# A change to a kernel

A Trainium2 kernel in Tile for eight cores. Each change is traced through the code before it is run; then its result is given, and at the end why.

## The inputs

From the reference program:

~~~python
D_MODEL = 1024
BATCH = 1
SEQ = 512
DEPTH = 2
DEC_BATCH = 1
DEC_SEQ = 512
PAST_LEN = 128
N_MIXERS = 2
N_A_LAYERS = (DEPTH + 1) // 2
N_B_LAYERS = DEPTH // 2
HEAD_DIM = 64
DILATION_PAIRS = ((128, 1), (512, 4), (2048, 16))
N_GROUPS_A = len(DILATION_PAIRS)
HEADS_PER_GROUP = 4
N_HEADS_A = N_GROUPS_A * HEADS_PER_GROUP
ATTN_WIDTH = N_HEADS_A * HEAD_DIM
CHUNK = 128
GATE_WIDTH = D_MODEL
N_SPATIAL_GROUPS = 8
SPATIAL_GROUP_WIDTH = GATE_WIDTH // N_SPATIAL_GROUPS
D_FF = 2816
CONV_WIDTH = 3
EPS = 1e-6
NEG_INF = -1e30
kernel_name = 'hybrid_dilated_attn_chunk_gmlp_encoder'
_drawn_inputs = setup_float32
def setup_float32(seed: int = 0) -> dict:
    key = jax.random.key(0)
    ks = jax.random.split(key, 18)
    f32 = jnp.float32
    def nrm(k, shape, scale):
        return jax.random.normal(k, shape, f32) * scale
    def gain(k, shape):
        return 1.0 + 0.02 * jax.random.normal(k, shape, f32)
    return {
        'x_prompt': nrm(ks[0], (BATCH, SEQ, D_MODEL), 1.0),
        'x_sample': nrm(ks[1], (DEC_BATCH, DEC_SEQ, D_MODEL), 1.0),
        'attn_norm_g': gain(ks[2], (N_A_LAYERS, D_MODEL)),
        'attn_w_qkv': nrm(ks[3], (N_A_LAYERS, D_MODEL, 3 * ATTN_WIDTH), D_MODEL ** -0.5),
        'attn_q_norm_g': gain(ks[4], (N_A_LAYERS, HEAD_DIM)),
        'attn_k_norm_g': gain(ks[5], (N_A_LAYERS, HEAD_DIM)),
        'attn_w_o': nrm(ks[6], (N_A_LAYERS, ATTN_WIDTH, D_MODEL), ATTN_WIDTH ** -0.5),
        'gmlp_norm_g': gain(ks[7], (N_B_LAYERS, D_MODEL)),
        'gmlp_w_in': nrm(ks[8], (N_B_LAYERS, D_MODEL, 2 * GATE_WIDTH), D_MODEL ** -0.5),
        'gmlp_v_norm_g': gain(ks[9], (N_B_LAYERS, GATE_WIDTH)),
        'gmlp_w_spatial': nrm(ks[10], (N_B_LAYERS, N_SPATIAL_GROUPS, CHUNK, CHUNK), CHUNK ** -0.5),
        'gmlp_b_spatial': gain(ks[11], (N_B_LAYERS, N_SPATIAL_GROUPS, CHUNK)),
        'gmlp_w_out': nrm(ks[12], (N_B_LAYERS, GATE_WIDTH, D_MODEL), GATE_WIDTH ** -0.5),
        'ffn_norm_g': gain(ks[13], (DEPTH, D_MODEL)),
        'ffn_w_up': nrm(ks[14], (DEPTH, D_MODEL, 2 * D_FF), D_MODEL ** -0.5),
        'ffn_conv_w': nrm(ks[15], (DEPTH, CONV_WIDTH, 2 * D_FF), CONV_WIDTH ** -0.5),
        'ffn_conv_b': nrm(ks[16], (DEPTH, 2 * D_FF), 0.02),
        'ffn_w_down': nrm(ks[17], (DEPTH, D_FF, D_MODEL), D_FF ** -0.5),
    }
def setup_float32(seed=0):
    import zlib
    import numpy as np
    out = dict(_drawn_inputs(seed))
    spreads = {}
    factors = {'attn_norm_g': 8.0,
     'attn_q_norm_g': 8.0,
     'attn_k_norm_g': 8.0,
     'gmlp_norm_g': 3.43,
     'gmlp_v_norm_g': 24.827,
     'gmlp_b_spatial': 24.855,
     'ffn_conv_b': 11.968,
     'ffn_norm_g': 8.0}
    for name, (base, spread) in spreads.items():
        noise = np.random.default_rng([zlib.crc32(name.encode()), seed]).standard_normal(out[name].shape)
        drawn = base * np.exp(spread * noise) if base else spread * noise
        out[name] = __import__('jax').numpy.asarray(drawn.astype(out[name].dtype))
    for name, factor in factors.items():
        out[name] = (out[name] * factor).astype(out[name].dtype)
    return out
def setup_inputs():
    return {k: jnp.asarray(v).astype(jnp.bfloat16) for k, v in setup_float32(0).items()}
~~~

## The kernel

This version passes the check below. Parts that the changes do not touch are left out, as marked.

~~~python
import ml_dtypes
import numpy as np
from concourse import bass, mybir
from concourse.kernels.custom_comms.operand import DstId, remote_transfer
from concourse.libnrt import (
    TRN2_NUM_CORES_PER_NODE as NODE,
    PhysicalAddress,
    get_dma_mask_from_physical,
    logical_to_physical_core_id,
)
BF = mybir.dt.bfloat16
F32 = mybir.dt.float32
F16 = mybir.dt.float16
OP = mybir.AluOpType
AF = mybir.ActivationFunctionType
ENG = mybir.EngineType
AX = mybir.AxisListType
EPS = 1e-6
PHYS = [[logical_to_physical_core_id(lg, nid, trn_type="TRN2") for lg in range(NODE)] for nid in range(2)]
def input_shard_spec():
    return {"ffn_w_down": (None, "hbm", None)}
def _tables():
# ... lines 23 to 36 left out
    ident = np.eye(128, dtype=np.float32)
    cst = np.concatenate([ident, nd], axis=1).astype(ml_dtypes.bfloat16)
    return cst, sl
def kernel(tc, ins, outs):
    nc = tc.nc
    PE, ACT, DVE, POOL, SP = nc.tensor, nc.scalar, nc.vector, nc.gpsimd, nc.sync
# ... lines 43 to 45 left out
    pid = SP.partition_id()
    hh = pid & 1
    head = pid & 3
# ... lines 49 to 51 left out
    with ExitStack() as es:
# ... lines 53 to 56 left out
        def T(shape, dt=BF, name=None, bufs=None, pool=None, tag=None):
            kw = {}
            if bufs is not None:
                kw["bufs"] = bufs
            if tag is not None:
                kw["tag"] = tag
            return (pool or sb).tile(list(shape), dt, name=name, **kw)
        def P1(shape, dt=F32, name="p1"):
            return ps_[0].tile(list(shape), dt, name=name, tag="b1", bufs=p1n[0])
        def warm(n):
            pt = ps_[0].tile([128, 4, 128], F32, name="pwm", tag="wm", bufs=1)
            for _ in range(n):
                PE.matmul(pt[:], ones32[:], ones32[:].unsqueeze(1).to_broadcast([128, 4, 128]), start=True, stop=True)
        def P2(shape, dt=F32, name="p2"):
            return ps_[0].tile(list(shape), dt, name=name, tag="b2", bufs=2)
# ... lines 72 to 78 left out
        finR = T([128, 2, 8, 512], name="finR")
        cst = T([128, 10 * 128], name="cst")
        ident = cst[:, 0:128]
        nd = cst[:, 128:]
        ident16 = T([128, 128], F16, name="ident16")
        ones32 = T([128, 128], name="ones32")
        ones1 = T([128, 1], name="ones1")
        mhalf = T([128, 24], F32, name="mhalf")
        wsT = T([128, 4, 128], name="wsT")
        gv = T([128, 512], name="gv")
        gcol = T([128, 4, 8], F32, name="gcol")
        qkcol = T([128, 2], F32, name="qkcol")
        bscol = T([128, 4], F32, name="bscol")
        ccol = [T([128, 4, 2, 11], F32, name=f"ccol{l}") for l in range(2)]
        x2T = T([128, 8, 256], name="x2T")
        sems = {}
        NS = 24
        cc = es.enter_context(
            tc.collective(
                replica_groups=[list(range(8))],
                shared_outs=[oT[:], finR[:]]
                + [t[:] for t in rcv0 + rcvg + rcvv + rcvf + halo],
                sems=NS,
            )
        )
        free_sems = list(cc.sems)
        def arms(engines=(ENG.Pool,)):
            for arm in tc.SwitchCoreId(list(engines), n=2 * NODE):
                phys = PHYS[arm.node_id_4 & 1]
                lg = arm.logical
                yield arm, lg % 8, lg - lg % 8, phys
        def xfer(arm, phys, base, dst_rank, src, dst, sem, engines=None):
            pd = phys[base + dst_rank]
            pa = PhysicalAddress.from_phys(pd)
            m = get_dma_mask_from_physical(arm.pa.phys, pd)
            if engines is not None:
                m &= engines
            return remote_transfer(
                dst_ids=[DstId(rid=pa.rid, pnc=pa.pnc)],
                dma_engine_mask=m,
                remote_sem=sem.sem,
                src=src,
                dst=dst,
            )
        def send_pair(dst, src):
            sem = free_sems.pop(0)
            for arm, r, base, phys in arms():
                cc.remote_dma_fused([xfer(arm, phys, base, r ^ 1, src, dst, sem)])
            return sem
        order = tc.manual_schedule(engines={ENG.PE, ENG.Activation, ENG.DVE, ENG.Pool, ENG.SP})
        es.enter_context(order)
        ap_ = ExitStack()
        at = ap_.enter_context(tc.sbuf_pool(name="at", bufs=1))
        lp = [at]
        xn = T([128, 4, 1024], name="xn", pool=at)
        wqk = T([128, 8, 6, 64], name="wqk", pool=at)
        wvr = T([128, 8, 3, 64], name="wvr", pool=at)
        wgq = T([128, 8, 384], F16, name="wgq", pool=at)
        wgv = T([128, 8, 192], F16, name="wgv", pool=at)
        wo = T([128, 2, 3, 1024], name="wo", pool=at)
        xT = T([128, 8, 512], name="xT", pool=at)
        xown = T([128, 8, 256], name="xown", pool=at)
        grow = T([8, 4, 128], name="grow", pool=at)
        qkrow = T([2, 64], name="qkrow", pool=at)
        ACT.dma_start(out=cst[:, 0:128], in_=cst_d[:, 0:128])
        with tc.If(pid < 4) as cnd:
            for b in range(4):
                SP.dma_start(out=xn[:, b], in_=ins["x_prompt"][0].rearrange("(p b) d -> p b d", b=4)[:, b])
        with cnd.Else():
            for b in range(4):
                SP.dma_start(out=xn[:, b], in_=ins["x_sample"][0].rearrange("(p b) d -> p b d", b=4)[:, b])
        ACT.dma_start(out=grow[:, 0], in_=ins["attn_norm_g"][0].rearrange("(k p) -> k p", p=128))
        slope = T([128, 3], F32, name="slope", pool=at)
        SP.dma_start(out=slope[:], in_=sl_d[bass.ds(head, 1)][0])
        wq_v = ins["attn_w_qkv"][0].rearrange("(k p) (s i d) -> p k s i d", p=128, i=4, d=64)
        for k in range(8):
            SP.dma_start(out=wqk[:, k], in_=wq_v[:, k, 0:6, bass.ds(head, 1), :])
        for j, nm in enumerate(("attn_q_norm_g", "attn_k_norm_g")):
            ACT.dma_start(out=qkrow[j : j + 1, :], in_=ins[nm][0:1, :])
        for k in range(8):
            SP.dma_start(out=wvr[:, k], in_=wq_v[:, k, 6:9, bass.ds(head, 1), :])
        SP.dma_start(out=cst[:, 128:], in_=cst_d[:, 128:])
        SP.dma_start(out=grow[:, 1], in_=ins["gmlp_norm_g"][0].rearrange("(k p) -> k p", p=128))
        SP.dma_start(out=grow[:, 2:4], in_=ins["ffn_norm_g"].rearrange("l (k p) -> k l p", p=128))
        bsrow = T([4, 128], name="bsrow", pool=at)
        SP.dma_start(out=bsrow[:], in_=ins["gmlp_b_spatial"][0][bass.ds(hh * 4, 4), :])
        crow = [T([11, 4, 2, 128], name=f"crow{l}", pool=at) for l in range(2)]
        for l in range(2):
            for t in range(3):
                cv = ins["ffn_conv_w"][l, t].rearrange("(s e m c) -> m s e c", s=2, e=2, m=11)
                SP.dma_start(out=crow[l][:, t], in_=cv[:, :, bass.ds(hh, 1), :])
            cv = ins["ffn_conv_b"][l].rearrange("(s e m c) -> m s e c", s=2, e=2, m=11)
            SP.dma_start(out=crow[l][:, 3], in_=cv[:, :, bass.ds(hh, 1), :])
        wo_v = ins["attn_w_o"][0].rearrange("(g j r) d -> r j g d", g=3, j=2)
        for j in range(2):
            for g in range(3):
                SP.dma_start(out=wo[:, j, g], in_=wo_v[:, j, g])
        GROUPS = [(0, 2), (2, 2), (4, 2), (6, 2), (8, 2), (10, 1)]
        def load_up_group(l, gi, gate=None):
            v = ins["ffn_w_up"][l].rearrange("(k p) (s f) -> p k s f", p=128, s=2)
            m0, n = GROUPS[gi]
            pairt = []
            for s in range(2):
                w = T([128, 8, n * 128], name=f"wup{l}_{m0}_{s}", tag="wup", bufs=12)
                if gate is not None:
                    gate.memset(w[:, 0:8:4, 0:1], 0.0)
                for k0 in (0, 4):
                    SP.dma_start(out=w[:, k0 : k0 + 4], in_=v[:, k0 : k0 + 4, s, bass.ds(hh * 1408 + m0 * 128, n * 128)])
                pairt.append(w)
            return pairt
        wup0 = [load_up_group(0, 0), load_up_group(0, 1)]
        DVE.memset(ones32[:], 32.0)
# ... lines 191 to 196 left out
        ACT.activation(dummy[:], dummy[:], AF.Exp)
        warm(12)
        ssx = T([128, 4], F32, name="ssx", pool=at)
        qn = [T([128, 6, 64], F16, name=f"qn{b}", pool=at) for b in range(4)]
        vn_ = [T([128, 192], name=f"v{b}", pool=at) for b in range(4)]
        qkT = T([64, 2, 3, 4, 128], F16, name="qkT", pool=at)
        s6s = [T([128, 6], F32, name=f"s6{b}", pool=at) for b in range(4)]
        pws = [T([128, 6], F32, name=f"pws{b}", pool=at) for b in range(4)]
        ee = T([128, 4], F32, name="ee", pool=at)
        vx = T([128, 4], F32, name="vx", pool=at)
        vpw = T([128, 4], F32, name="vpw", pool=at)
        xTv = xT[:].rearrange("p k (u b) -> p k b u", b=4)
        def x_transpose(b):
            for hf in range(2):
                pt = (P1, P2)[hf]([128, 4, 128], BF, name=f"pxT{b}{hf}")
                for k in range(4):
                    PE.transpose(pt[:, k], xn[:, b, (4 * hf + k) * 128 : (4 * hf + k + 1) * 128], ident)
                if hf == 0:
                    DVE.tensor_copy(xTv[:, 0:4, b], pt[:])
                else:
                    ACT.copy(xTv[:, 4:8, b], pt[:])
        def x_square(b):
            jk = xown[:, 4 * (b // 2) : 4 * (b // 2) + 4].rearrange("p a t -> p (a t)")
            ACT.activation(jk, xn[:, b], AF.Square, accum_out=ssx[:, b : b + 1])
        def col_transpose(dst, row, n):
            pt = P1([128, 8], BF, name="pcol")
            cols = row.shape[1]
            PE.transpose(pt[:cols, :n], row, ident[:n, :n])
            DVE.tensor_copy(dst, pt[:cols, :n])
        pq = [None] * 4
        def qk_mm(bs):
            for b in bs:
                pq[b] = P1([128, 6, 64], name=f"pqk{b}") if b < 3 else ps_[0].tile([128, 6, 64], F32, name="pqk3", tag="wm", bufs=1)
            for k in range(8):
                for b in bs:
                    PE.matmul(pq[b][:].rearrange("p a d -> p (a d)"), xTv[:, k, b], wgq[:, k], start=(k == 0), stop=(k == 7))
        def qk_stat(b):
            sq = T([128, 6, 64], F32, name=f"sqq{b}", pool=at, tag="sqq", bufs=2)
            ACT.activation(sq[:], pq[b][:], AF.Square)
            DVE.tensor_scalar(ee[:, b : b + 1], ssx[:, b : b + 1], 64 * EPS / 1024, 64 * EPS * EPS, op0=OP.mult, op1=OP.add)
            DVE.tensor_reduce(s6s[b][:], sq[:], AX.X, OP.add)
            DVE.tensor_scalar(s6s[b][:], s6s[b][:], ee[:, b : b + 1], None, op0=OP.add)
        def qk_pow(b, t=None):
            c = slice(0, 6) if t is None else slice(3 * t, 3 * t + 3)
            POOL.tensor_tensor(pws[b][:, c], s6s[b][:, c], mhalf[:, c], op=OP.pow)
        qraw = [None] * 4
        qr_t = T([128, 4, 3, 64], F32, name="qr_t", tag="x13")
        def q_raw(b):
            qraw[b] = qr_t[:, b - 1]
            ACT.copy(qraw[b], pq[b][:, 0:3])
        def qk_norm(b, t=None):
            c = slice(0, 6) if t is None else slice(3 * t, 3 * t + 3)
            n = c.stop - c.start
            src = qraw[b] if t == 0 and qraw[b] is not None else pq[b][:, c]
            DVE.tensor_tensor(qn[b][:, c], src, pws[b][:, c].unsqueeze(2).to_broadcast([128, n, 64]), op=OP.mult)
        pvv = [None, None]
        def v_mm(b):
            if b % 2 == 0:
                pvv[b // 2] = P1([128, 2, 192], name=f"pvv{b}") if b == 0 else ps_[0].tile([128, 2, 192], F32, name="pvv2", tag="wm", bufs=1)
            for k in range(8):
                PE.matmul(pvv[b // 2][:, b % 2], xTv[:, k, b], wgv[:, k], start=(k == 0), stop=(k == 7))
        def qk_t(b, t):
            pt = (P1, P2)[t]([64, 3, 128], F16, name=f"pqkT{b}{t}")
            for a in range(3):
                PE.transpose(pt[:, a], qn[b][:, 3 * t + a], ident16[:])
            if t == 0 and b == 2:
                ACT.activation(qkT[:, 0, :, b], pt[:], AF.Copy, scale=qkcol[0:64, 0:1])
            elif t == 0:
                DVE.tensor_scalar(qkT[:, 0, :, b], pt[:], qkcol[0:64, 0:1], None, op0=OP.mult)
            else:
                ACT.copy(qkT[:, 1, :, b], pt[:])
        stage = [T([64, 2, 3, 128], name=f"stage{c}", pool=at) for c in range(2)]
        Pr, Zs, Dz, PTs, Ss = [None] * 4, [None] * 4, [None] * 4, [None] * 4, [None] * 4
        def s_parts(b):
            S = Ss[b]
            return [
                (S[:, 0:512], qkT[:, 0, 0, b], qkT[:, 1, 0].rearrange("p a c -> p (a c)"), nd[:, (3 - b) * 128 : (7 - b) * 128]),
                (S[:, 512:640], qkT[:, 0, 1, b], qkT[:, 1, 1, b], nd[:, 7 * 128 : 8 * 128]),
                (S[:, 640:768], qkT[:, 0, 2, b], qkT[:, 1, 2, b], nd[:, 8 * 128 : 9 * 128]),
            ]
        def bias(b):
            Ss[b] = P2([128, 768], name=f"S{b}")
            for g, (o, q, k, n) in enumerate(s_parts(b)):
                PE.matmul(o, dhi[:, g], n, start=(g < 2), stop=False)
        def scores(b):
            for g, (o, q, k, n) in enumerate(s_parts(b)):
                PE.matmul(o, q, k, start=False, stop=(g != 1))
        def smax(b):
            S = Ss[b]
            nm = T([128, 1], F32, name=f"nm{b}", pool=at)
            Zs[b] = T([128, 1], F32, name=f"zs{b}", pool=at)
            DVE.tensor_reduce(nm[:], S[:], AX.X, OP.max, negate=True)
            Pr[b] = T([128, 768], name=f"pr{b}", pool=at, tag="pr", bufs=2)
            ACT.activation(Pr[b][:], S[:], AF.Exp, bias=nm[:], scale=1.0, accum_out=Zs[b][:])
        def inv_z(b):
            rz = T([128, 1], F32, name=f"rz{b}", pool=at)
            DVE.reciprocal(rz[:], Zs[b][:])
            Dz[b] = T([128, 128], F16, name=f"dz{b}", pool=at, tag="dz", bufs=2)
            DVE.tensor_scalar(Dz[b][:], ident16[:], rz[:], 32.0, op0=OP.mult, op1=OP.mult)
        def ptr(b):
            pt = [P1([128, 3, 128], name=f"pPT{b}_{e}") for e in range(2)]
            PTs[b] = T([128, 6, 128], name=f"PT{b}", pool=at, tag="PT", bufs=2)
            for j in range(6):
                PE.matmul(pt[j // 3][:, j % 3], Pr[b][:, j * 128 : (j + 1) * 128], Dz[b][:], start=True, stop=True)
            ACT.copy(PTs[b][:, 0:3], pt[0][:])
            DVE.tensor_copy(PTs[b][:, 3:6], pt[1][:])
        def pv(b):
            po = P1([64, 3, 128], name=f"po{b}")
            for j in range(4):
                PE.matmul(po[:, 0], vn_[j][:, 0:64], PTs[b][:, j], start=(j == 0), stop=(j == 3))
            PE.matmul(po[:, 1], vn_[b][:, 64:128], PTs[b][:, 4], start=True, stop=True)
            PE.matmul(po[:, 2], vn_[b][:, 128:192], PTs[b][:, 5], start=True, stop=True)
            o = stage[b // 2][:].rearrange("d h g (u v) -> d v g h u", v=2)[:, b & 1]
            ACT.copy(o, po[:].rearrange("d g (h u) -> d g h u", h=2))
        def send_o(c):
            sem = free_sems.pop(0)
            for arm, r, base, phys in arms():
                i = r & 3
                ts = []
                for j in range(4):
                    ts.append(
                        xfer(
                            arm, phys, base, (r & 4) + j,
                            stage[c][:, j >> 1],
                            oT[(i % 2) * 64 : (i % 2) * 64 + 64, i // 2, c],
                            sem,
                            engines=0x1111 << j,
                        )
                    )
                cc.remote_dma_fused(ts)
            return sem
        for b in range(4):
            x_transpose(b)
            if b == 0:
                DVE.tensor_copy(ident16[:], ident)
                col_transpose(gcol[:, 0], grow[:, 0], 8)
        col_transpose(qkcol[0:64, :], qkrow[:], 2)
        x_square(0)
        x_square(1)
        x_square(2)
        for k in range(8):
            DVE.tensor_scalar(wgq[:, k], wqk[:, k].rearrange("p a d -> p (a d)"), gcol[:, 0, k : k + 1], None, op0=OP.mult)
        DVE.tensor_scalar(qkcol[0:64, 0:1], qkcol[0:64, 0:1], qkcol[0:64, 1:2], 8.0, op0=OP.mult, op1=OP.mult)
        def wgv_scale(k0, k1):
            for k in range(k0, k1):
                DVE.tensor_scalar(wgv[:, k], wvr[:, k].rearrange("p a d -> p (a d)"), gcol[:, 0, k : k + 1], None, op0=OP.mult)
        dhi = T([128, 3, 128], F16, name="dhi", pool=at)
        for g in range(3):
            POOL.tensor_scalar(dhi[:, g], ident, slope[:, g : g + 1], None, op0=OP.mult)
        wgv_scale(0, 5)
        qk_mm((0, 1))
        qk_stat(0)
        qk_pow(0)
        qk_stat(1)
        qk_pow(1, 1)
        x_square(3)
        wgv_scale(5, 7)
        qk_mm((2,))
        qk_stat(2)
        qk_pow(2, 1)
        qk_norm(0)
        wgv_scale(7, 8)
        qk_mm((3,))
        qk_stat(3)
        qk_pow(3, 1)
        q_raw(1)
        q_raw(2)
        qk_t(0, 1)
        qk_norm(1, 1)
        v_mm(0)
        DVE.tensor_scalar(vx[:], ssx[:], 1024 * EPS, None, op0=OP.add)
        qk_pow(1, 0)
        POOL.tensor_tensor(vpw[:], vx[:], mhalf[:, 0:4], op=OP.pow)
        qk_norm(2, 1)
# ... lines 371 to 379 left out
        for h in range(2):
            for q in range(2):
                POOL.tensor_copy(xown[:, 4 * q : 4 * q + 4, h * 128 : h * 128 + 128], xT[:, 4 * q : 4 * q + 4, bass.ds(bq_g * 256 + h * 128, 128)])
        pw_ = {}
        x1T = T([128, 8, 256], name="x1T", tag="x13")
        xo_v = xown[:].rearrange("p k (u c v) -> p k c u v", c=2, v=2)
        def w_o(c, dh, pool=None):
            pt = P1([128, 4, 128], name=f"pwo{c}{dh}")
            pw_[c, dh] = pt
            for e in range(4):
                d = 4 * dh + e
                for j in range(2):
                    for g in range(3):
                        PE.matmul(
                            pt[:, e], wo[:, j, g, d * 128 : (d + 1) * 128], oT[:, j, c, g],
                            start=(j == 0 and g == 0), stop=False,
                        )
                PE.matmul(pt[:, e].rearrange("p (u v) -> p u v", v=2), ident, xo_v[:, d, c], start=False, stop=True)
        def cat(t, c):
            return t.rearrange("p (u c v) -> p c u v", c=2, v=2)[:, c]
        def x1_out(c, dh, F):
            pt = pw_[c, dh]
            xg = F.xg
            if dh == 1:
                x1c = xn[:, 2 + c, 0:512].rearrange("p (k t) -> p k t", k=4)
            sq = F.sq_half(c, dh)
            ds_ = slice(4 * dh, 4 * dh + 4)
            o = x1T[:, ds_].rearrange("p d (u c v) -> p c d u v", c=2, v=2)[:, c]
            if dh == 0:
                src = pt
                ACT.activation(sq, pt[:], AF.Square)
            else:
                src = x1c
                DVE.tensor_copy(x1c, pt[:])
                DVE.tensor_tensor(sq, x1c, x1c, op=OP.mult)
            for e in range(4):
                d = 4 * dh + e
                i = src[:, e].rearrange("p (u v) -> p u v", v=2)
                dst = cat(xg[:, d, 1:257], c)
                if dh == 0:
                    ACT.activation(dst, i, AF.Copy, scale=gcol[:, 2, d : d + 1])
                else:
                    DVE.tensor_scalar(dst, i, gcol[:, 2, d : d + 1], None, op0=OP.mult)
            if dh == 0:
                ACT.copy(o, pt[:].rearrange("p d (u v) -> p d u v", v=2))
            else:
                POOL.tensor_copy(o, x1c.rearrange("p d (u v) -> p d u v", v=2))
        NR = 4
        class Ffn:
            def __init__(self, l, xg, hT, gT, X, wup):
                self.l, self.xg, self.hT, self.gT, self.X, self.wup = l, xg, hT, gT, X, wup
                self.raw, self.yr, self.sqt, self.pn = {}, {}, [None, None], None
            def w_of(self, m, s):
                gi = m // 2
                return self.wup[gi][s], m - GROUPS[gi][0]
            def raw_mm(self, m, cols, new):
                for s in range(2):
                    if new:
                        self.raw[m, s] = P1([128, 256], name=f"pr{self.l}_{m}_{s}")
                    w, mi = self.w_of(m, s)
                    for k in range(8):
                        PE.matmul(
                            cols(self.raw[m, s][:]), w[:, k, mi * 128 : (mi + 1) * 128], cols(self.xg[:, k, 1:257]),
                            start=(k == 0), stop=(k == 7),
                        )
            def raw_save(self, m):
                for s in range(2):
                    y = T([128, 258], name=f"yr{self.l}_{m}_{s}", pool=lp[0], tag=f"yr{m}{s}", bufs=1)
                    POOL.memset(y[:, 0:258:257], 0.0)
                    ACT.copy(y[:, 1:257], self.raw[m, s][:])
                    self.yr[m, s] = y
            def sq_half(self, c, dh):
                if dh == 0:
                    self.sqt[c] = xn[:, c].rearrange("p (k t) -> p k t", k=8)
                return self.sqt[c][:, 4 * dh : 4 * dh + 4]
            def sq(self, c):
                X = self.X[:, :, c * 128 : (c + 1) * 128]
                self.sqt[c] = T([128, 8, 128], name=f"sqf{self.l}{c}", pool=lp[0], tag=f"sq{c}", bufs=1)
                DVE.tensor_tensor(self.sqt[c][:], X, X, op=OP.mult)
            def pss(self, c):
                if self.pn is None:
                    self.pn = P1([128, 2], name=f"pn{self.l}")
                for k in range(8):
                    PE.matmul(self.pn[:, c : c + 1], self.sqt[c][:, k], ones1[:], start=(k == 0), stop=(k == 7))
            def rstd(self):
                l = self.l
                sse = T([128, 2], F32, name=f"sse{l}", pool=lp[0])
                DVE.tensor_scalar(sse[:], self.pn[:], 1024 * EPS, None, op0=OP.add)
                pw = T([128, 2], F32, name=f"pwf{l}", pool=lp[0])
                POOL.tensor_tensor(pw[:], sse[:], mhalf[:, 0:2], op=OP.pow)
                self.dg = T([128, 2, 128], name=f"dgf{l}", pool=lp[0])
                for c in range(2):
                    DVE.tensor_scalar(self.dg[:, c], ident, pw[:, c : c + 1], None, op0=OP.mult)
# ... lines 473 to 492 left out
            def scale_raw(self, m):
                for s in range(2):
                    y = self.yr[m, s]
                    DVE.tensor_tensor(y[:, 1:257], y[:, 1:257], Rt[self.l][:], op=OP.mult)
            def halo_in(self):
                cc.wait_inc(self.sem, 16, acquire=[halo[self.l][:]])
            def h_scale(self):
                l = self.l
                for q in range(2):
                    ks = slice(4 * q, 4 * q + 4)
                    DVE.tensor_tensor(
                        self.hT[:, ks, 1:257], self.xg[:, ks, 1:257],
                        Rt[l][:].unsqueeze(1).to_broadcast([128, 4, 256]), op=OP.mult,
                    )
            def h_edge(self):
                DVE.tensor_copy(self.hT[:, :, 0:258:257].rearrange("p k s -> p s k"), halo[self.l][:])
            def halo_mm(self):
                self.ph = P1([128, NR, 2, 2], name=f"ph{self.l}")
                for m in range(NR):
                    for s in range(2):
                        w, mi = self.w_of(m, s)
                        for k in range(8):
                            PE.matmul(self.ph[:, m, s], w[:, k, mi * 128 : (mi + 1) * 128], halo[self.l][:, :, k], start=(k == 0), stop=(k == 7))
                self.yh = T([128, 2, NR, 2], F32, name=f"yh{self.l}", pool=lp[0])
                for e in range(2):
                    DVE.tensor_tensor(
                        self.yh[:, e], self.ph[:, :, :, e], ccol[self.l][:, 2 * e, :, 0:NR].rearrange("p s m -> p m s"), op=OP.mult,
                    )
            def conv_raw(self, m):
                self.conv(m, [self.yr[m, s][:] for s in range(2)], True)
            def edge_fix(self, m):
                acc = self.racc[m]
                for s in range(2):
                    DVE.tensor_tensor(acc[s][:, 0:256:255], acc[s][:, 0:256:255], self.yh[:, :, m, s], op=OP.add)
            def full(self, m):
                pts = []
                for s in range(2):
                    pt = P1([128, 258], name=f"pu{self.l}_{m}_{s}")
                    pts.append(pt[:])
                    w, mi = self.w_of(m, s)
                    for k in range(8):
                        PE.matmul(pt[:], w[:, k, mi * 128 : (mi + 1) * 128], self.hT[:, k], start=(k == 0), stop=(k == 7))
                self.conv(m, pts)
# ... lines 536 to 565 left out
            def silu(self):
                if self.pend is None:
                    return
                m, acc = self.pend
                self.pend = None
                sg = T([128, 256], name=f"sg_{self.l}_{m}", pool=lp[0], tag="sg", bufs=2)
                ACT.activation(sg[:], acc[0][:], AF.Silu)
                (DVE if m == 10 else POOL).tensor_tensor(self.gT[:, m], sg[:], acc[1][:], op=OP.mult)
            def run(self, cb, gate):
                full = lambda t: t
                self.raw_mm(0, cb, False)
                self.raw_save(0)
                self.pss(1)
                self.rstd()
                self.raw_mm(1, cb, False)
                self.raw_save(1)
                self.bcast(gate)
                self.scale_raw(0)
                self.h_scale()
                self.raw_mm(2, full, True)
                self.conv_raw(0)
                self.scale_raw(1)
                self.raw_save(2)
                self.raw_mm(3, full, True)
                self.halo_in()
                self.h_edge()
                self.conv_raw(1)
                self.raw_save(3)
                self.scale_raw(2)
                self.halo_mm()
                self.conv_raw(2)
                self.edge_fix(0)
                self.edge_fix(1)
                self.silu_raw(0)
                self.scale_raw(3)
                self.silu_raw(1)
                self.edge_fix(2)
                self.conv_raw(3)
                self.edge_fix(3)
                self.full(4)
                self.silu_raw(2)
                self.silu_raw(3)
                for m in range(5, 11):
                    self.full(m)
                self.silu()
            def silu_raw(self, m):
                pend, self.pend = self.pend, (m, self.racc[m])
                self.silu()
                self.pend = pend
        def partial_out(psum, dh, xprev, rcv, snd, t, c):
            ds_ = slice(4 * dh, 4 * dh + 4)
            ACT.copy(snd[:, ds_], psum[:])
            DVE.tensor_tensor(t[:, ds_], psum[:], xprev[:, ds_, c * 128 : (c + 1) * 128], op=OP.add)
            return send_pair(rcv[:, ds_], snd[:, ds_])
        h0T = T([128, 8, 258], name="h0T", tag="hT")
        xg0 = T([128, 8, 258], name="xg0", tag="xg")
        gT0 = T([128, 11, 256], name="gT0", tag="gT")
        F0 = Ffn(0, xg0, h0T, gT0, x1T, wup0)
        def v_out(c):
            for b in (2 * c, 2 * c + 1):
                ACT.activation(vn_[b][:], pvv[c][:, b % 2], AF.Copy, scale=vpw[:, b : b + 1])
        def col_consts():
            pt = P1([128, 4, 8], BF, name="pcolg")
            for j in range(1, 4):
                PE.transpose(pt[:, j], grow[:, j], ident[:8, :8])
            PE.transpose(pt[:, 0, 0:4], bsrow[:], ident[:4, :4])
            DVE.tensor_copy(gcol[:, 1:4], pt[:, 1:4])
            DVE.tensor_copy(bscol[:], pt[:, 0, 0:4])
            pt = P1([128, 2, 8, 16], BF, name="pcc")
            for l in range(2):
                for t in range(4):
                    for s in range(2):
                        PE.transpose(pt[:, l, t * 2 + s, 0:11], crow[l][:, t, s], ident[:11, :11])
            for l in range(2):
                DVE.tensor_copy(ccol[l][:].rearrange("p t s m -> p (t s) m"), pt[:, l, :, 0:11])
        qk_norm(1, 0)
        scores(0)
        smax(0)
        qk_t(1, 0)
        v_mm(1)
# ... lines 646 to 651 left out
        qk_t(2, 0)
        inv_z(0)
        qk_norm(3, 0)
        inv_z(1)
        qk_t(3, 0)
        v_mm(3)
        bias(2)
        v_out(1)
        scores(2)
        smax(2)
        ptr(0)
        ptr(1)
        bias(3)
        scores(3)
        inv_z(2)
        smax(3)
        pv(0)
        warm(1)
        pv(1)
        semA = send_o(0)
        ptr(2)
        pv(2)
        inv_z(3)
        warm(1)
        ptr(3)
        col_consts()
        warm(1)
        pv(3)
        semB = send_o(1)
        ACT.activation(dummy[:], dummy[:], AF.Silu)
        cc.wait_inc(semA, 16, acquire=[oT[:, :, 0]])
        w_o(0, 0)
        x1_out(0, 0, F0)
        w_o(0, 1)
        x1_out(0, 1, F0)
        psx.close()
        ps_[0] = es.enter_context(tc.psum_pool(name="ps8", bufs=1, reuse_waits="tile"))
        p1n[0] = 7
        ca = lambda t: cat(t, 0)
        cb = lambda t: cat(t, 1)
        cc.wait_inc(semB, 16, acquire=[oT[:, :, 1]])
        w_o(1, 0)
        x1_out(1, 0, F0)
        w_o(1, 1)
        x1_out(1, 1, F0)
        F0.pss(0)
        F0.raw_mm(0, ca, True)
        F0.raw_mm(1, ca, True)
        wup0.append(load_up_group(0, 2, DVE))
        ap_.close()
        lp[0] = es.enter_context(tc.sbuf_pool(name="late", bufs=1, reuse_waits="tile"))
        win = T([128, 8, 2, 512], name="win", pool=lp[0])
        wout = T([128, 4, 1024], name="wout", pool=lp[0])
        wsn = T([128, 4, 128], name="wsn", pool=lp[0])
        gvr = T([128, 512], name="gvr", pool=lp[0])
        wdn0 = T([128, 11, 1024], name="wdn0", tag="wdn", bufs=1)
        def gate0():
            for gi in range(3, 6):
                wup0.append(load_up_group(0, gi, DVE if gi == 3 else None))
            dv = ins["ffn_w_down"][0].rearrange("(m p) d -> p m d", p=128)
            for m in range(0, 11, 2):
                SP.dma_start(out=wdn0[:, m : min(11, m + 2)], in_=dv[:, m : min(11, m + 2)])
            win_v = ins["gmlp_w_in"][0].rearrange("(k p) (s f) -> p k s f", p=128, s=2)
            for s in (1, 0):
                for k0 in range(0, 8, 2):
                    SP.dma_start(out=win[:, k0 : k0 + 2, s], in_=win_v[:, k0 : k0 + 2, s, bass.ds(hh * 512, 512)])
            SP.dma_start(out=wsn[:], in_=ins["gmlp_w_spatial"][0].rearrange("g p q -> p g q")[:, bass.ds(hh * 4, 4), :])
            SP.dma_start(out=gvr[:], in_=ins["gmlp_v_norm_g"][0:1, bass.ds(hh * 512, 512)].to_broadcast([128, 512]))
        F0.run(cb, gate0)
        ACT.activation(dummy[:], dummy[:], AF.Gelu_apprx_tanh)
# ... lines 722 to 730 left out
        def resid_in(c, t, rcv, sems_, Xn, xg, gidx):
            for q in range(2):
                ks = slice(4 * q, 4 * q + 4)
                cc.wait_inc(sems_[q], 16, acquire=[rcv[:, ks]])
                DVE.tensor_tensor(Xn[:, ks, c * 128 : (c + 1) * 128], t[:, ks], rcv[:, ks], op=OP.add)
                for k in range(4 * q, 4 * q + 4):
                    src = Xn[:, k, c * 128 : (c + 1) * 128]
                    if k % 2 == 0:
                        ACT.activation(xg[:, k], src, AF.Copy, scale=gcol[:, gidx, k : k + 1])
                    else:
                        DVE.tensor_scalar(xg[:, k], src, gcol[:, gidx, k : k + 1], None, op0=OP.mult)
        def g_in(c):
            resid_in(c, tt[c], rcv0[c], sem0[c], x2T, xgm[c], 1)
            sqg[c] = T([128, 8, 128], name=f"sqg{c}", pool=lp[0], tag=f"sq{c}", bufs=1)
            X = x2T[:, :, c * 128 : (c + 1) * 128]
            DVE.tensor_tensor(sqg[c][:], X, X, op=OP.mult)
        sem0 = [[None, None], [None, None]]
        for c in range(2):
            for dh in range(2):
                if c == 0 and dh == 0:
                    pds = [P1([128, 128], name=f"pdq{d}") for d in range(4)]
                    for m0, m1 in ((0, 8), (8, 11)):
                        for d in range(4):
                            for m in range(m0, m1):
                                PE.matmul(pds[d][:], wdn0[:, m, d * 128 : (d + 1) * 128], gT0[:, m, 0:128], start=(m == 0), stop=(m == 10))
                    for d in range(4):
                        ACT.copy(snd[0][:, d], pds[d][:])
                        DVE.tensor_tensor(tt[0][:, d], pds[d][:], x1T[:, d, 0:128], op=OP.add)
                    sem0[0][0] = send_pair(rcv0[0][:, 0:4], snd[0][:, 0:4])
                    continue
                pd = P1([128, 4, 128], name=f"pd{c}{dh}")
                for d in range(4 * dh, 4 * dh + 4):
                    for m in range(11):
# ... lines 764 to 787 left out
        def g_u(c):
            pu_ = P1([128, 512], name=f"pgu{c}")
            for k in range(8):
                PE.matmul(pu_[:], xgm[c][:, k], win[:, k, 0], start=(k == 0), stop=(k == 7))
            ACT.activation(ut[c][:], pu_[:], AF.Gelu_apprx_tanh, scale=scg[c][:])
        def v_stat(c):
            DVE.tensor_tensor_reduce(vg[c][:], vt[c][:], vt[c][:], 1.0, 0.0, OP.mult, OP.add, ssv[c][:])
            sem = send_pair(rcvv[c][:], ssv[c][:])
            DVE.tensor_tensor(vg[c][:], vt[c][:], gv[:], op=OP.mult)
            return sem
        def v_norm(c, sem):
            cc.wait_inc(sem, 16, acquire=[rcvv[c][:]])
            st = T([128, 1], F32, name=f"st{c}", pool=lp[0])
            DVE.tensor_scalar(st[:], ssv[c][:], rcvv[c][:], 1024 * EPS, op0=OP.add, op1=OP.add)
            rv = T([128, 1], F32, name=f"rv{c}", pool=lp[0])
            POOL.tensor_tensor(rv[:], st[:], mhalf[:, 0:1], op=OP.pow)
            vq = vt[c]
            DVE.tensor_scalar(vq[:], vg[c][:], rv[:], None, op0=OP.mult)
            return vq
        def g_spatial(c, vq):
            pS = P1([128, 4, 128], name=f"pS{c}")
            y = T([128, 4, 128], name=f"y{c}", pool=lp[0], tag="y", bufs=2)
            for g in range(4):
                PE.matmul(pS[:, g], wsT[:, g], vq[:, g * 128 : (g + 1) * 128], start=True, stop=True)
            for g in range(4):
                DVE.scalar_tensor_tensor(y[:, g], pS[:, g], bscol[:, g : g + 1], ut[c][:, g * 128 : (g + 1) * 128], op0=OP.add, op1=OP.mult)
            return y
        def g_yt(c, y):
            yT = T([128, 4, 128], name=f"yT{c}", pool=lp[0], tag="yT", bufs=2)
            for hf in range(2):
                pt = P1([128, 2, 128], BF, name=f"pyT{c}{hf}")
                for g in range(2):
                    PE.transpose(pt[:, g], y[:, 2 * hf + g], ident)
                o = yT[:, 2 * hf : 2 * hf + 2]
                if hf == 0:
                    ACT.copy(o, pt[:])
                else:
                    DVE.tensor_copy(o, pt[:])
            return yT
        semg = [[None, None], [None, None]]
        tg = [T([128, 8, 128], name=f"tg{c}", pool=lp[0]) for c in range(2)]
        def g_out(c, yT, dhs=(0, 1)):
            for dh in dhs:
                po = P1([128, 4, 128], name=f"pgo{c}{dh}")
                for d in range(4 * dh, 4 * dh + 4):
                    for g in range(4):
                        PE.matmul(po[:, d - 4 * dh], wout[:, g, d * 128 : (d + 1) * 128], yT[:, g], start=(g == 0), stop=(g == 3))
                semg[c][dh] = partial_out(po, dh, x2T, rcvg[c], snd[c], tg[c], c)
        wout_v = ins["gmlp_w_out"][0].rearrange("(k p) d -> p k d", p=128)
        for e in range(2):
            SP.dma_start(out=wout[:, 2 * e : 2 * e + 2], in_=wout_v[:, bass.ds(hh * 4 + 2 * e, 2), :])
        g_v(0)
        g_in(1)
# ... lines 841 to 862 left out
        g_out(1, yT1, (0,))
        resid_in(0, tg[0], rcvg[0], semg[0], x3T, xg1[:, :, 1:129], 3)
        g_out(1, yT1, (1,))
        F1.sq(0)
        wup1.append(load_up_group(1, 3, DVE))
        wup1.append(load_up_group(1, 4))
        for m in range(2):
            F1.raw_mm(m, lambda t: t[:, 0:128], True)
        resid_in(1, tg[1], rcvg[1], semg[1], x3T, xg1[:, :, 129:257], 3)
        F1.sq(1)
        F1.pss(0)
        wdn1 = T([128, 11, 1024], name="wdn1", tag="wdn", bufs=1)
        def gate1():
            wup1.append(load_up_group(1, 5, DVE))
            dv = ins["ffn_w_down"][1].rearrange("(m p) d -> p m d", p=128)
            for half, off in ((1, (1 - hh) * 512), (0, hh * 512)):
                for m0 in range(0, 11, 3):
                    m1 = min(11, m0 + 3)
                    SP.dma_start(out=wdn1[:, m0:m1, half * 512 : half * 512 + 512], in_=dv[:, m0:m1, bass.ds(off, 512)])
        F1.run(lambda t: t[:, 128:256], gate1)
        x3own = T([128, 4, 256], name="x3own", pool=lp[0])
        POOL.tensor_copy(x3own[:], x3T[:, bass.ds((pid_g & 1) * 4, 4), :])
        fin = [tg[c][:, 0:4].rearrange("p d t -> p (d t)") for c in range(2)]
        semf = [None, None]
        semo = []
        def other_half(c):
            cs = slice(c * 128, (c + 1) * 128)
            po = P1([128, 512], name=f"pfo{c}")
            for m in range(11):
                PE.matmul(po[:], gT1[:, m, cs], wdn1[:, m, 512:1024], start=(m == 0), stop=(m == 10))
            sf = snd[c][:, 0:4].rearrange("p d t -> p (d t)")
            ACT.copy(sf, po[:])
            semf[c] = send_pair(rcvf[c][:], sf)
        def own_half(c, f0, f1):
            cs = slice(c * 128, (c + 1) * 128)
            pd = P1([128, f1 - f0], name=f"pfw{c}{f0}")
            for m in range(11):
                PE.matmul(pd[:], gT1[:, m, cs], wdn1[:, m, f0:f1], start=(m == 0), stop=(m == 10))
                if m == 0:
                    for j in range(f0 // 128, f1 // 128):
                        PE.matmul(pd[:, j * 128 - f0 : (j + 1) * 128 - f0], x3own[:, j, cs], ident, start=False, stop=False)
            if f0 == 0:
                cc.wait_inc(semf[c], 16, acquire=[rcvf[c][:]])
            DVE.tensor_tensor(fin[c][:, f0:f1], pd[:], rcvf[c][:, f0:f1], op=OP.add)
            sem = free_sems.pop(0)
            for arm, r, base, phys in arms():
                cc.remote_dma_fused([xfer(arm, phys, base, 0, fin[c][:, f0:f1], finR[:, c, r, f0:f1], sem)])
            return sem
        def store(c, f0, f1, sem):
            for arm, r, base, phys in arms((ENG.Pool, ENG.SP)):
                if r == 0:
                    cc.wait_inc(sem, 4 * 16 + 4 * 8, acquire=[finR[:, c, :, f0:f1]])
                    for a in range(2):
                        o = outs[a][0].rearrange("(b c p) (e f) -> c p b e f", b=2, c=2, e=2)[c][:, :, :, f0:f1]
                        i = finR[:, c, a * 4 : a * 4 + 4, f0:f1].rearrange("p (b e) f -> p b e f", b=2)
                        if f1 - f0 == 512:
                            SP.dma_start(out=o, in_=i)
                        else:
                            for e in range(2):
                                SP.dma_start(out=o[:, :, e], in_=i[:, :, e])
        other_half(0)
        s0 = own_half(0, 0, 512)
        other_half(1)
        store(0, 0, 512, s0)
# ... lines 927 to 931 left out
~~~

## The check

Each version is built for the chip and then run in the instruction-level simulator with its race detector on. The run must end, and the outputs must be finite and agree with the reference within bounds. A version can fail by a data race, a semaphore race, a deadlock, NaN or inf, wrong values, a read of memory that it has not written, or a refusal by the build. The simulator fills memory that was never written with NaN and refuses most reads of bytes that still belong to an earlier tile. Tile gives a tile its slot at its first write; tiles of one tag take their slots in the order in which the code first writes them, while other ready work may be reordered; a deadlock over slots is found when the kernel is built.

## Change 1, to the kernel above

~~~diff
--- before.py
+++ after.py
@@ -141,25 +141,31 @@
         grow = T([8, 4, 128], name="grow", pool=at)
         qkrow = T([2, 64], name="qkrow", pool=at)
         ACT.dma_start(out=cst[:, 0:128], in_=cst_d[:, 0:128])
-        with tc.If(pid < 4) as cnd:
-            for b in range(4):
-                SP.dma_start(out=xn[:, b], in_=ins["x_prompt"][0].rearrange("(p b) d -> p b d", b=4)[:, b])
-        with cnd.Else():
-            for b in range(4):
-                SP.dma_start(out=xn[:, b], in_=ins["x_sample"][0].rearrange("(p b) d -> p b d", b=4)[:, b])
+        def load_x(bs):
+            with tc.If(pid < 4) as cnd:
+                for b in bs:
+                    SP.dma_start(out=xn[:, b], in_=ins["x_prompt"][0].rearrange("(p b) d -> p b d", b=4)[:, b])
+            with cnd.Else():
+                for b in bs:
+                    SP.dma_start(out=xn[:, b], in_=ins["x_sample"][0].rearrange("(p b) d -> p b d", b=4)[:, b])
+        wq_v = ins["attn_w_qkv"][0].rearrange("(k p) (s i d) -> p k s i d", p=128, i=4, d=64)
+        load_x((0, 1))
+        for k in range(4):
+            SP.dma_start(out=wqk[:, k], in_=wq_v[:, k, 0:6, bass.ds(head, 1), :])
+        load_x((2,))
         ACT.dma_start(out=grow[:, 0], in_=ins["attn_norm_g"][0].rearrange("(k p) -> k p", p=128))
+        for j, nm in enumerate(("attn_q_norm_g", "attn_k_norm_g")):
+            ACT.dma_start(out=qkrow[j : j + 1, :], in_=ins[nm][0:1, :])
+        ACT.dma_start(out=grow[:, 1], in_=ins["gmlp_norm_g"][0].rearrange("(k p) -> k p", p=128))
+        ACT.dma_start(out=grow[:, 2:4], in_=ins["ffn_norm_g"].rearrange("l (k p) -> k l p", p=128))
+        for k in range(4, 8):
+            SP.dma_start(out=wqk[:, k], in_=wq_v[:, k, 0:6, bass.ds(head, 1), :])
+        load_x((3,))
         slope = T([128, 3], F32, name="slope", pool=at)
         SP.dma_start(out=slope[:], in_=sl_d[bass.ds(head, 1)][0])
-        wq_v = ins["attn_w_qkv"][0].rearrange("(k p) (s i d) -> p k s i d", p=128, i=4, d=64)
-        for k in range(8):
-            SP.dma_start(out=wqk[:, k], in_=wq_v[:, k, 0:6, bass.ds(head, 1), :])
-        for j, nm in enumerate(("attn_q_norm_g", "attn_k_norm_g")):
-            ACT.dma_start(out=qkrow[j : j + 1, :], in_=ins[nm][0:1, :])
         for k in range(8):
             SP.dma_start(out=wvr[:, k], in_=wq_v[:, k, 6:9, bass.ds(head, 1), :])
         SP.dma_start(out=cst[:, 128:], in_=cst_d[:, 128:])
-        SP.dma_start(out=grow[:, 1], in_=ins["gmlp_norm_g"][0].rearrange("(k p) -> k p", p=128))
-        SP.dma_start(out=grow[:, 2:4], in_=ins["ffn_norm_g"].rearrange("l (k p) -> k l p", p=128))
         bsrow = T([4, 128], name="bsrow", pool=at)
         SP.dma_start(out=bsrow[:], in_=ins["gmlp_b_spatial"][0][bass.ds(hh * 4, 4), :])
         crow = [T([11, 4, 2, 128], name=f"crow{l}", pool=at) for l in range(2)]
@@ -208,7 +214,7 @@
         xTv = xT[:].rearrange("p k (u b) -> p k b u", b=4)
         def x_transpose(b):
             for hf in range(2):
-                pt = (P1, P2)[hf]([128, 4, 128], BF, name=f"pxT{b}{hf}")
+                pt = (P2 if hf or b == 3 else P1)([128, 4, 128], BF, name=f"pxT{b}{hf}")
                 for k in range(4):
                     PE.transpose(pt[:, k], xn[:, b, (4 * hf + k) * 128 : (4 * hf + k + 1) * 128], ident)
                 if hf == 0:
@@ -223,13 +229,20 @@
             cols = row.shape[1]
             PE.transpose(pt[:cols, :n], row, ident[:n, :n])
             DVE.tensor_copy(dst, pt[:cols, :n])
+        def gain_consts():
+            pt = P1([128, 4, 8], BF, name="pcolg")
+            for j in range(1, 4):
+                PE.transpose(pt[:, j], grow[:, j], ident[:8, :8])
+            DVE.tensor_copy(gcol[:, 1:4], pt[:, 1:4])
         pq = [None] * 4
-        def qk_mm(bs):
+        def qk_mm(bs, mid=None):
             for b in bs:
                 pq[b] = P1([128, 6, 64], name=f"pqk{b}") if b < 3 else ps_[0].tile([128, 6, 64], F32, name="pqk3", tag="wm", bufs=1)
             for k in range(8):
                 for b in bs:
                     PE.matmul(pq[b][:].rearrange("p a d -> p (a d)"), xTv[:, k, b], wgq[:, k], start=(k == 0), stop=(k == 7))
+                if k == 4 and mid is not None:
+                    mid()
         def qk_stat(b):
             sq = T([128, 6, 64], F32, name=f"sqq{b}", pool=at, tag="sqq", bufs=2)
             ACT.activation(sq[:], pq[b][:], AF.Square)
@@ -307,7 +320,10 @@
             PE.matmul(po[:, 1], vn_[b][:, 64:128], PTs[b][:, 4], start=True, stop=True)
             PE.matmul(po[:, 2], vn_[b][:, 128:192], PTs[b][:, 5], start=True, stop=True)
             o = stage[b // 2][:].rearrange("d h g (u v) -> d v g h u", v=2)[:, b & 1]
-            ACT.copy(o, po[:].rearrange("d g (h u) -> d g h u", h=2))
+            if b == 2:
+                ACT.copy(o, po[:].rearrange("d g (h u) -> d g h u", h=2))
+            else:
+                DVE.tensor_copy(o, po[:].rearrange("d g (h u) -> d g h u", h=2))
         def send_o(c):
             sem = free_sems.pop(0)
             for arm, r, base, phys in arms():
@@ -325,37 +341,44 @@
                     )
                 cc.remote_dma_fused(ts)
             return sem
-        for b in range(4):
-            x_transpose(b)
-            if b == 0:
-                DVE.tensor_copy(ident16[:], ident)
-                col_transpose(gcol[:, 0], grow[:, 0], 8)
+        x_transpose(0)
+        DVE.tensor_copy(ident16[:], ident)
+        col_transpose(gcol[:, 0], grow[:, 0], 8)
+        x_transpose(1)
         col_transpose(qkcol[0:64, :], qkrow[:], 2)
+        DVE.tensor_scalar(qkcol[0:64, 0:1], qkcol[0:64, 0:1], qkcol[0:64, 1:2], 8.0, op0=OP.mult, op1=OP.mult)
+        gain_consts()
         x_square(0)
         x_square(1)
-        x_square(2)
-        for k in range(8):
-            DVE.tensor_scalar(wgq[:, k], wqk[:, k].rearrange("p a d -> p (a d)"), gcol[:, 0, k : k + 1], None, op0=OP.mult)
-        DVE.tensor_scalar(qkcol[0:64, 0:1], qkcol[0:64, 0:1], qkcol[0:64, 1:2], 8.0, op0=OP.mult, op1=OP.mult)
+        def wgq_scale(k0, k1):
+            for k in range(k0, k1):
+                DVE.tensor_scalar(wgq[:, k], wqk[:, k].rearrange("p a d -> p (a d)"), gcol[:, 0, k : k + 1], None, op0=OP.mult)
         def wgv_scale(k0, k1):
             for k in range(k0, k1):
                 DVE.tensor_scalar(wgv[:, k], wvr[:, k].rearrange("p a d -> p (a d)"), gcol[:, 0, k : k + 1], None, op0=OP.mult)
         dhi = T([128, 3, 128], F16, name="dhi", pool=at)
         for g in range(3):
             POOL.tensor_scalar(dhi[:, g], ident, slope[:, g : g + 1], None, op0=OP.mult)
-        wgv_scale(0, 5)
-        qk_mm((0, 1))
+        def mid2():
+            x_transpose(2)
+            x_square(2)
+            wgq_scale(5, 8)
+        def mid3():
+            x_transpose(3)
+        wgq_scale(0, 5)
+        qk_mm((0, 1), mid2)
+        wgv_scale(0, 3)
         qk_stat(0)
         qk_pow(0)
         qk_stat(1)
         qk_pow(1, 1)
+        qk_mm((2,), mid3)
+        wgv_scale(3, 6)
         x_square(3)
-        wgv_scale(5, 7)
-        qk_mm((2,))
         qk_stat(2)
         qk_pow(2, 1)
         qk_norm(0)
-        wgv_scale(7, 8)
+        wgv_scale(6, 8)
         qk_mm((3,))
         qk_stat(3)
         qk_pow(3, 1)
@@ -624,13 +647,7 @@
         def v_out(c):
             for b in (2 * c, 2 * c + 1):
                 ACT.activation(vn_[b][:], pvv[c][:, b % 2], AF.Copy, scale=vpw[:, b : b + 1])
-        def col_consts():
-            pt = P1([128, 4, 8], BF, name="pcolg")
-            for j in range(1, 4):
-                PE.transpose(pt[:, j], grow[:, j], ident[:8, :8])
-            PE.transpose(pt[:, 0, 0:4], bsrow[:], ident[:4, :4])
-            DVE.tensor_copy(gcol[:, 1:4], pt[:, 1:4])
-            DVE.tensor_copy(bscol[:], pt[:, 0, 0:4])
+        def conv_consts():
             pt = P1([128, 2, 8, 16], BF, name="pcc")
             for l in range(2):
                 for t in range(4):
@@ -665,16 +682,15 @@
         scores(3)
         inv_z(2)
         smax(3)
+        warm(1)
         pv(0)
-        warm(1)
         pv(1)
         semA = send_o(0)
+        inv_z(3)
         ptr(2)
-        pv(2)
-        inv_z(3)
         warm(1)
         ptr(3)
-        col_consts()
+        pv(2)
         warm(1)
         pv(3)
         semB = send_o(1)
@@ -696,6 +712,8 @@
         x1_out(1, 1, F0)
         F0.pss(0)
         F0.raw_mm(0, ca, True)
+        conv_consts()
+        col_transpose(bscol[:], bsrow[:], 4)
         F0.raw_mm(1, ca, True)
         wup0.append(load_up_group(0, 2, DVE))
         ap_.close()
@@ -882,7 +900,7 @@
         F1.run(lambda t: t[:, 128:256], gate1)
         x3own = T([128, 4, 256], name="x3own", pool=lp[0])
         POOL.tensor_copy(x3own[:], x3T[:, bass.ds((pid_g & 1) * 4, 4), :])
-        fin = [tg[c][:, 0:4].rearrange("p d t -> p (d t)") for c in range(2)]
+        fin = [finR[:, c, 0] for c in range(2)]
         semf = [None, None]
         semo = []
         def other_half(c):
@@ -906,12 +924,16 @@
             DVE.tensor_tensor(fin[c][:, f0:f1], pd[:], rcvf[c][:, f0:f1], op=OP.add)
             sem = free_sems.pop(0)
             for arm, r, base, phys in arms():
-                cc.remote_dma_fused([xfer(arm, phys, base, 0, fin[c][:, f0:f1], finR[:, c, r, f0:f1], sem)])
+                if r != 0:
+                    cc.remote_dma_fused([xfer(arm, phys, base, 0, fin[c][:, f0:f1], finR[:, c, r, f0:f1], sem)])
             return sem
+        def n_inc(phys, base):
+            to = phys[base]
+            return sum(bin(get_dma_mask_from_physical(phys[base + j], to)).count("1") for j in range(1, 8))
         def store(c, f0, f1, sem):
             for arm, r, base, phys in arms((ENG.Pool, ENG.SP)):
                 if r == 0:
-                    cc.wait_inc(sem, 4 * 16 + 4 * 8, acquire=[finR[:, c, :, f0:f1]])
+                    cc.wait_inc(sem, n_inc(phys, base), acquire=[finR[:, c, :, f0:f1]])
                     for a in range(2):
                         o = outs[a][0].rearrange("(b c p) (e f) -> c p b e f", b=2, c=2, e=2)[c][:, :, :, f0:f1]
                         i = finR[:, c, a * 4 : a * 4 + 4, f0:f1].rearrange("p (b e) f -> p b e f", b=2)
~~~

### Trace

1. The diff in order.
 - Loads: `load_x` splits the `If`/`Else` load of `xn` into blocks for b = 0,1, then 2, then 3, between the `wqk` loads. `grow[:, 1]` and `grow[:, 2:4]` move to ACT's queue.
 - `x_transpose`: both halves of b=3 take tag `b2`.
 - `gain_consts` is new (`b1`, writes `gcol[:, 1:4]`). `qk_mm` gets a `mid` callback after k=4.
 - `pv`: DVE evacuates b = 0, 1, 3.
 - Front order: `mid2` and `mid3` carry transposes 2 and 3. `wgq_scale` and `wgv_scale` are split.
 - `col_consts` becomes `conv_consts`, later, with `bscol` through `col_transpose`.
 - Tail of attention: `inv_z(3)`, `ptr(2)`, `ptr(3)`, `pv(2)`, `pv(3)`.
 - End: `fin` is `finR[:, c, 0]`, rank 0 sends nothing, and the wait is `n_inc`.

2. Loads. Do the three blocks cover `xn`? b = 0,1 / 2 / 3 fill all four rows, each with an `Else` directly after its `If`. `wqk` k = 0..3 and 4..7 cover eight. `grow[:, 0]`, `[:, 1]` and `[:, 2:4]` are all written, as is `qkrow`, ahead of the PE transposes that read them. `slope` is loaded before the POOL `dhi` product in program order, so that read carries a tracked dependency.

3. `b1` slots in the front. The earlier code holds `pq[0]`, `pq[1]` and `pq[2]` live until `qk_norm(0)`, so `b1` has at least three slots. `b2` tiles of `[128, 768]` F32 are 3072 bytes, two banks each, four banks for two; `wm` is one, leaving three for `b1`. New order: pxT00, pcol, pxT10, pcol, pcolg, pq0, pq1, pxT20, pq2. Can pxT20 be placed while pq0 and pq1 are open? Yes, in the third slot; the earlier tiles end in DVE copies already queued.

4. Then pq2 needs pxT20's slot. Its only reader is `DVE.tensor_copy(xTv[:, 0:4, b], pt[:])`, queued in `mid2` ahead of `wgv_scale(0, 3)`. That copy waits only for transposes PE issues before pq2. At `mid3` all three slots hold pq tiles, and a `b1` request would hang, since pq0 is last read by `qk_norm(0)` later on DVE. `P2 if hf or b == 3 else P1` sends pxT30 and pxT31 to `b2`, whose prior tiles pxT11 and pxT21 are read by ACT copies already issued. No cycle.

5. Does a transpose inside an open accumulation disturb pq0? The Trainium skill's PSUM page says a `first_mm` clears bits over its own 2 KiB bank only. pxT20 and pxT21 lie in banks apart from pq0 and pq1, and pxT30 and pxT31 in banks apart from pq0, pq1 and pq2. The k=5..7 matmuls therefore still add.

6. Operands across the split. PE k=0..4 uses `wgq` from `wgq_scale(0, 5)`; k=5,6,7 uses `wgq_scale(5, 8)` queued on DVE in `mid2`, with PE waiting. DVE's work before it is the pxT20 copy, which needs PE transposes placed before k=5. `qk_mm((2,))` reads `xTv[:, k, 2]`, written in `mid2`; `qk_mm((3,))` reads b=3 from `mid3`. `ssx` columns: 0 and 1 early, 2 in `mid2`, 3 before `qk_stat(3)`. `wgv` parts 0-3, 3-6, 6-8 are complete before `v_mm(0)`. `x_square(2)` and `x_square(3)` share the scrap `xown[:, 4:8]` on ACT, and Tile tracks that.

7. `gain_consts`: transposes j = 1, 2, 3 write `pt[:, 1:4]`, and only that range is copied, so no unwritten PSUM is read. Each output is 8 bf16, an even run at a 16-byte step, which meets the PSUM page's pair rule.

8. `pv` on DVE: input is PSUM `[64, 3, 2, 64]` F32, output is SBUF bf16 with step 2 in u; one PSUM input, legal. For stage[1] ACT writes v=0 and DVE writes v=1: disjoint 2-byte elements. `send_o` reads both through tracked dependencies.

9. Attention tail slots. `PT` has 2: PT2 takes PT0's slot after `pv(0)`, PT3 takes PT1's after `pv(1)`, both issued earlier. `dz`: Dz3 takes Dz1's after `ptr(1)`. `b1`: po0, po1, pPT2_0, pPT2_1, pPT3_0, pPT3_1, po2, po3. pPT2_1 waits for po0's DVE copy, queued before `inv_z(3)`, so DVE is not stuck behind it. `inv_z(3)` waits for ACT's Exp of b=3, issued before. pPT3_0 and pPT3_1 need po1 and pPT2 evacuations, all queued. po2 follows. `wm`: `warm(1)` comes after `v_out(1)` has read pvv2. No hang.

10. `conv_consts` now runs in `ps8` with seven slots: pwo10, pwo11, pn0, raw00, raw01, pcc, pcol fill seven. raw10 and raw11 need pwo10 and pwo11 back, or pcc and pcol; all their readers in `x1_out(1, ·)` and the DVE copies are issued already. `crow` and `bsrow` are in pool `at`, and the reads precede `ap_.close()`. First readers of `ccol` are `halo_mm` and `conv_raw` in `F0.run`; `bscol` waits until `g_spatial`. `x1_out` reads `gcol[:, 2]`, written in the front. `bscol`: row `[4, 128]` gives `pt[:128, :4]`, matching `[128, 4]`.

11. End. Does local `fin` collide with arrivals? Remote writes land on rank 0 at `finR[:, c, r]`, r = 1..7; DVE there writes index 0. On other ranks nothing arrives in `finR`, and their send reads index 0 after the DVE add. Index 0 on rank 0 is thus written in place under the name that `store` reads.

12. Count. The old wait of 4·16 + 4·8 = 96 covered eight senders. `send_o` masks 0x1111 << j over four sources against 16, so near-group masks hold 16 engines, one increment each. Without rank 0's own 16 the sum is 3·16 + 4·8 = 80. `n_inc` sums popcounts over j = 1..7 with the sender first and receiver second, as in `xfer`: 80, every increment required. Does the SP store also wait for DVE's index 0? `acquire=[finR[:, c, :, f0:f1]]` and the DMA both name that tile range, so Tile orders them behind the DVE write.

13. Partly unseen: the lines after the last `store`, `bcast`, `conv`. Weighing: no printed line shows a fault. The riskiest new access is the local write of `finR[:, c, 0]` beside remote arrivals, closed by `if r != 0` and the matching `n_inc`; next is the `b1` pressure at `mid3`, closed by the `b == 3` choice. The forecast is a pass.

Verdict before the run: it passes the check (chance of passing: 82 in 100).

### Result

The version passed the check.

## Why change 1 passed

A near version deadlocked:

~~~text
concourse.bass_interp.DeadlockException: Deadlock detected!
Tile pxT30_363 (needed by I-364, InstMatmult from kernel.py::219) is waiting for a slot of tag 'b1' of pool 'ps' (bufs=3); all of that tag's slots are held by pqk0_308, pqk1_309, pqk2_357.
If the tiles on a line above must be live at the same time, raise bufs= for their tag or give some of them another tag.
Core 0, ins I-365, InstMatmult from kernel.py::219 deadlocked waiting for instruction I-364, InstMatmult from kernel.py::219 to start in instruction I-365
Core 0, ins I-366, InstMatmult from kernel.py::219 deadlocked waiting for instruction I-364, InstMatmult from kernel.py::219 to start in instruction I-366
[cut]
~~~

From that version to this one:

~~~diff
--- before.py
+++ after.py
@@ -215,5 +215,5 @@
         def x_transpose(b):
             for hf in range(2):
-                pt = (P1, P2)[hf]([128, 4, 128], BF, name=f"pxT{b}{hf}")
+                pt = (P2 if hf or b == 3 else P1)([128, 4, 128], BF, name=f"pxT{b}{hf}")
                 for k in range(4):
                     PE.transpose(pt[:, k], xn[:, b, (4 * hf + k) * 128 : (4 * hf + k + 1) * 128], ident)
~~~

The tightest place is `mid3`, which runs inside `qk_mm((2,), mid3)` after k == 4. Tag `b1` of pool `ps` has three slots, and `pqk0`, `pqk1` and `pqk2` hold all of them. `pqk0` is last read by `qk_norm(0)`, which DVE's queue reaches only after `qk_stat(2)`. That needs a finished `pqk2`, whose k = 5 to 7 matmuls come after the transposes of `mid3` on PE. A `b1` tile requested there closes a cycle.

`pt = (P2 if hf or b == 3 else P1)(...)` sends both halves of b = 3 to `b2`. The earlier `b2` tiles there, `pxT11` and `pxT21`, are emptied by ACT copies already issued.

The near version kept `(P1, P2)[hf]`. The message names `pxT30_363` waiting for a slot of `b1` (bufs=3), held by `pqk0_308`, `pqk1_309` and `pqk2_357`, so the pair is certain.

The old kernel carried the same `(P1, P2)[hf]` line, but all four `x_transpose` calls preceded `qk_mm`, so no `pqk` tile was open.

The deciding rule is that a tile must have a slot before its first write. It comes from the check's slot rule and the message. Tile raised the deadlock on slots, so that version has no program for a chip.

The trace in hindsight. The forecast was right. Step 4 decided it: it names the three open `pq` tiles at `mid3`, the late read by `qk_norm(0)`, and the move to `b2`, which avoids the cycle the near version ran into.



Step 3 derived three slots from bank sizes because the initial `p1n` is not printed; the message's bufs=3 confirms it. Step 12 infers 16 and 8 engines per mask, since `get_dma_mask_from_physical` is not printed; 3·16 + 4·8 = 80 fits the old 96 less 16, and the pass settles that `n_inc` matches in the simulator. `bcast` and `conv` stayed unseen. Chip behaviour: not run.

To carry over. When work that takes a PSUM tile is moved into the middle of an accumulation, count the slots of its tag held at that point, and check whether the read that frees one is queued behind the accumulation itself.
